# A change to a kernel

A Trainium2 kernel in Tile. Each change is traced through the code before it is run; then its result is given, and at the end why.

## The inputs

From the reference program:

~~~python
D_MODEL = 1024
BATCH = 1
SEQ = 512
DEPTH = 2
N_A_LAYERS = DEPTH // 2
N_B_LAYERS = DEPTH - N_A_LAYERS
HEAD_DIM = 64
MIX_WIDTH = D_MODEL
MEM_HEADS = 4
MEM_WIDTH = MEM_HEADS * HEAD_DIM
MAIN_WIDTH = MIX_WIDTH - MEM_WIDTH
CHUNK = 128
A_GROUPS = 6
A_GROUP_DIM = MAIN_WIDTH // A_GROUPS
FOX_HEADS = MAIN_WIDTH // HEAD_DIM
Q_BLOCK = 128
N_MEM = 256
D_FF = -(-8 * D_MODEL // (3 * 256)) * 256
RMS_EPS = 1e-6
LN_EPS = 1e-5
FORGET_BIAS = 4.0
kernel_name = "yoco_gmlp_fox_memory_hybrid"
_drawn_inputs = setup_inputs
def setup_inputs(seed: int = 0) -> dict:
    key = jax.random.key(seed)
    ks = jax.random.split(key, 24)
    f32 = jnp.float32
    def dense(k, shape, fan_in):
        return jax.random.normal(k, shape, f32) * (fan_in ** -0.5)
    def gain(k, shape):
        return 1.0 + 0.05 * jax.random.normal(k, shape, f32)
    x = jax.random.normal(ks[0], (BATCH, SEQ, D_MODEL), f32)
    mem = jax.random.normal(ks[1], (BATCH, N_MEM, D_MODEL), f32)
    w_shared_kv = jnp.concatenate([
        dense(ks[19], (D_MODEL, 2 * MAIN_WIDTH), D_MODEL),
        0.1 * dense(ks[20], (D_MODEL, FOX_HEADS), D_MODEL)], axis=-1)
    return {
        'x': x,
        'mem': mem,
        'ln_mix_pre': gain(ks[2], (DEPTH, D_MODEL)),
        'ln_mix_post': gain(ks[3], (DEPTH, D_MODEL)),
        'ln_ffn_pre': gain(ks[4], (DEPTH, D_MODEL)),
        'ln_ffn_post': gain(ks[5], (DEPTH, D_MODEL)),
        'ln_mem': gain(ks[6], (DEPTH, D_MODEL)),
        'w_mem_kv': dense(ks[7], (DEPTH, D_MODEL, 2 * MEM_WIDTH), D_MODEL),
        'w_out': dense(ks[8], (DEPTH, MIX_WIDTH, D_MODEL), MIX_WIDTH),
        'w_ffn_gate': dense(ks[9], (DEPTH, D_MODEL, D_FF), D_MODEL),
        'w_ffn_up': dense(ks[10], (DEPTH, D_MODEL, D_FF), D_MODEL),
        'w_ffn_down': dense(ks[11], (DEPTH, D_FF, D_MODEL), D_FF),
        'w_in_a': dense(ks[12], (N_A_LAYERS, D_MODEL, 2 * MAIN_WIDTH + MEM_WIDTH), D_MODEL),
        'w_spatial': dense(ks[13], (N_A_LAYERS, A_GROUPS, CHUNK, CHUNK), CHUNK),
        'b_spatial': 1.0 + 0.05 * jax.random.normal(ks[14], (N_A_LAYERS, A_GROUPS, CHUNK), f32),
        'ln_v_g': gain(ks[15], (N_A_LAYERS, MAIN_WIDTH)),
        'ln_v_b': 0.02 * jax.random.normal(ks[16], (N_A_LAYERS, MAIN_WIDTH), f32),
        'ln_shared': gain(ks[17], (D_MODEL,)),
        'w_shared_kv': w_shared_kv,
        'b_forget': FORGET_BIAS + 0.1 * jax.random.normal(ks[18], (FOX_HEADS,), f32),
        'w_in_b': dense(ks[21], (N_B_LAYERS, D_MODEL, MAIN_WIDTH + MEM_WIDTH), D_MODEL),
    }
def setup_inputs(seed=0):
    import zlib
    import numpy as np
    out = dict(_drawn_inputs(seed))
    spreads = {}
    factors = {'ln_mem': 5.18,
     'ln_v_b': 5.969,
     'b_forget': 28.472,
     'b_spatial': 2.788,
     'ln_v_g': 4.021,
     'ln_shared': 8.0}
    for name, (base, spread) in spreads.items():
        noise = np.random.default_rng([zlib.crc32(name.encode()), seed]).standard_normal(out[name].shape)
        drawn = base * np.exp(spread * noise) if base else spread * noise
        out[name] = jnp.asarray(drawn.astype(out[name].dtype))
    for name, factor in factors.items():
        out[name] = (out[name] * factor).astype(out[name].dtype)
    return out
~~~

## The kernel

This version passes the check below. Parts that the changes do not touch are left out, as marked.

~~~python
from contextlib import ExitStack, contextmanager
import concourse.bass as bass
import concourse.tile as tile
from concourse import mybir
from concourse._compat import with_exitstack
F32 = mybir.dt.float32
F32R = mybir.dt.float32r
BF16 = mybir.dt.bfloat16
AF = mybir.ActivationFunctionType
ALU = mybir.AluOpType
AX = mybir.AxisListType
PSUM = bass.MemoryType.PSUM
P = 128
T = 512
D = 1024
KT = 8
TB = T // P
NMEM = 256
MAIN = 768
NG = 6
HID = 22
HEADS = 12
MH = 4
RMS_EPS = 1e-6
LN_EPS = 1e-5
NEG = -1.0e30
WIDE = 256 + HEADS
G_MIX_PRE, G_MIX_POST, G_FFN_PRE, G_FFN_POST, G_MEM, G_SHARED = 0, 2, 4, 6, 8, 10
HALVES = ((0, 256), (256, 512))
FULL = (0, 512)
RA, R0, RB, R1, U0 = (0.6,0.4,0.25,0.45,6)
ORDER = (6, 7, 0, 1, 2, 3, 4, 5)
@with_exitstack
def hybrid(ctx: ExitStack, tc: tile.TileContext, i: dict, out: bass.AP):
    nc = tc.nc
    cp = ctx.enter_context(tc.tile_pool(name="const", bufs=1))
    ap = ctx.enter_context(tc.tile_pool(name="acts", bufs=36))
    yp = ctx.enter_context(tc.tile_pool(name="plain", bufs=12))
    tp = ctx.enter_context(tc.tile_pool(name="temps", bufs=4))
    wp = ctx.enter_context(tc.tile_pool(name="weights", bufs=4))
    sp = ctx.enter_context(tc.tile_pool(name="small", bufs=8))
    pp = ctx.enter_context(tc.tile_pool(name="psum", bufs=3, space=PSUM))
    dp = ctx.enter_context(tc.tile_pool(name="scratch", bufs=1, space=bass.MemoryType.DRAM))
    n_of = {}
    last_load, last_exp, last_split, last_hi, last_turn = [None], [None], [None], [None], [None]
    def name(s):
        n_of[s] = n_of.get(s, 0) + 1
        return f"{s}_{n_of[s]}"
    def act(s, dt=F32R, shape=(P, T)):
        return ap.tile(list(shape), dt, tag="a", name=name(s))
    def plain(s, shape=(P, T), dt=F32):
        return yp.tile(list(shape), dt, tag="y", name=name(s))
    def prob(s, shape=(P, T)):
        return tp.tile(list(shape), F32, tag="p", name=name(s), bufs=6)
    def temp(s, shape=(P, T), tag="t", bufs=4, dt=F32):
        return tp.tile(list(shape), dt, tag=tag, name=name(s), bufs=bufs)
    def small(s, n=4, dt=F32):
        return sp.tile([P, n], dt, tag=f"s{n}", name=name(s))
    def ps(tag, shape=(P, T), s="ps"):
        return pp.tile(list(shape), F32, tag=tag, name=name(s), bufs=2 if tag == "tr" else 3)
    V, A, PE, G = nc.vector, nc.scalar, nc.tensor, nc.gpsimd
    idle = temp("idle", dt=BF16)
    V.memset(idle, 0.0)
    o = ps("tr", s="idle")
    for _ in range(11):
        PE.matmul(o, idle[:, :P], idle, start=True, stop=True)
    gains = cp.tile([P, 11 * 8 + 8], F32, name="gains")
    nc.scalar.dma_start(gains, i["gains"])
    def gain(block, k):
        c = block * KT + k
        return gains[:, c : c + 1]
    ident = cp.tile([P, P], F32, name="ident")
# ... lines 73 to 76 left out
    tri = cp.tile([P, T], F32R, name="tri")
    G.affine_select(out=tri, in_=tmp, pattern=[[1, T]], compare_op=ALU.is_ge,
                    fill=0.0, base=0, channel_multiplier=-1)
    ident_b = cp.tile([P, P], BF16, name="ident_b")
# ... lines 81 to 85 left out
    neg = cp.tile([P, P], BF16, name="neg")
    V.tensor_copy(neg, neg_f[:, :P])
    avg = cp.tile([P, 1], F32, name="avg")
    V.memset(avg, 1.0 / D)
    mhalf = cp.tile([P, 4], F32, name="mhalf")
    V.memset(mhalf, -0.5)
    rms_eps = cp.tile([P, 1], F32, name="rms_eps")
    V.memset(rms_eps, RMS_EPS)
    early = cp.tile([P, 1], F32, name="early")
    A.activation(early, avg, AF.Copy, scale=2.0)
    def pair_of_parts(n=512, aside=False):
        if aside:
            return act("whi"), act("wlo")
        return tuple(wp.tile([P, 2 * WIDE], F32R, tag=t, name=name("w" + t), bufs=8)[:, :n] for t in ("hi", "lo"))
    def cut(pair, w):
        return [(pair[0][:, d : d + w], pair[1][:, d : d + w]) for d in range(0, pair[0].shape[1], w)]
    def raw_tile():
        return wp.tile([P, 1024], F32, tag="raw", name=name("raw"), bufs=4)
    def load(dst, src):
        last_load[0] = nc.sync.dma_start(dst, src)
        credit[1] += credit[0]
        while credit[1] >= 1:
            credit[1] -= 1
            sums_ahead()
    def loaded(src):
        raw = raw_tile()
        load(raw, src)
        return raw
    two_sums, to_sum, credit = {}, [], [0, 0]
    def order_of_sums(layer):
        gates = lambda m: [("w_gate", layer, m)]
        ups = lambda m: [("w_up", layer, m)]
        downs = lambda k: [("w_down", layer, k), ("w_down", layer, k + 2)]
        for k0 in range(2, 22, 4):
            to_sum.extend(gates(k0) + (downs(k0 - 4) if k0 > 2 else []) + ups(k0) + gates(k0 + 2) + ups(k0 + 2))
    def sums_ahead():
        if to_sum:
            w, layer, m = to_sum.pop(0)
            both = two_sums[w, layer, m] = dp.tile([P, 1040], F32, tag=name("sums"), name=name("sums"))[:, :1024]
# ... lines 125 to 135 left out
    def sums_of(*key):
        while key not in two_sums:
            sums_ahead()
        return two_sums[key]
    def prepared(src, shape, eng=None):
        raw = wp.tile([P, 1024], F32, tag="raw", name=name("raw"), bufs=4)
        n = shape[0] * shape[1]
        dst = raw[:, :n].rearrange("p (a b) -> p a b", a=src.shape[1]) if len(src.shape) == 3 else raw[:, :n]
        load(dst, src)
        return weight_parts(raw, shape, eng)
    def weight_parts(raw, shape, eng=None):
        n = shape[0] * shape[1]
        parts = []
        for d in range(0, n, 512):
            pair = pair_of_parts(min(512, n - d))
            split(raw[:, d : min(d + 512, n)], *pair, eng)
            parts += cut(pair, shape[1])
        return parts
    def moving_pair(src, aside=False):
        raw = wp.tile([P, 1024], F32, tag="raw", name=name("raw"), bufs=4)
        load(raw.rearrange("p (m c) -> p m c", m=4), src)
        four = raw.rearrange("p (m k c) -> p m k c", m=4, k=2)
        parts = []
        for x in range(2):
            hi, lo = (t.rearrange("p (m c) -> p m c", m=4) for t in pair_of_parts(aside=aside))
            split(four[:, :, x, :], hi, lo)
            parts.append((hi, lo))
        return parts
    def out_weights(layer, kp, dh, aside=False):
        return moving_pair(i["w_out"][layer, 4 * dh : 4 * dh + 4, :, 256 * kp : 256 * kp + 256]
                           .rearrange("m p c -> p m c"), aside)
    def down_weights(layer, k, dh, aside=False):
        return moving_pair(i["w_down"][layer, 4 * dh : 4 * dh + 4, :, k : k + 2, :]
                           .rearrange("m p k c -> p m (k c)"), aside)
    def token_products(o, x, w, tb, start, stop):
        c = slice(tb * P, (tb + 1) * P)
        mm3(o.rearrange("p (m c) -> p m c", c=P), (x[0][:, c], x[1][:, c]), w, start, stop)
    def mm3(o, w, x, start, stop, more=False):
        PE.matmul(o, w[0], x[0], start=start, stop=False, skip_group_check=more)
        PE.matmul(o, w[0], x[1], start=False, stop=False, skip_group_check=more)
        return PE.matmul(o, w[1], x[0], start=False, stop=stop, skip_group_check=more)
# ... lines 177 to 179 left out
        def step(b, k):
            return mm3(outs[b], ws[b][k], (xs[k][0][:, c0:c1], xs[k][1][:, c0:c1]), k == 0, k == nk - 1)
# ... lines 182 to 191 left out
    def queue(blocks):
        fs, loads = [], {}
        for load, some in blocks:
            loads.setdefault(max(len(fs) - 3, 0), []).append(load)
            fs += some
        def run(n):
            for f in (*loads.get(n, ()), fs[n]):
                f()
        return [lambda n=n: run(n) for n in range(len(fs))]
    def take(pieces, n):
        some = pieces[:n]
        del pieces[:n]
        return some
    @contextmanager
    def behind(*some):
        with ExitStack() as stack:
            for x in some:
                stack.enter_context(tc.issue_after(x.ins))
            yield
    def later(src_dst):
        with tc.issue_after(last_load[0].ins):
            for dst, src in src_dst:
                nc.sync.dma_start(dst, src)
    def split(src, hi, lo, eng=None):
        last_hi[0] = A.copy(hi, src)
        last_split[0] = last_hi[0], (eng or V).tensor_sub(lo, src, hi)
    def scaled_parts(src, g, hi, lo):
        last_hi[0] = A.activation(hi, src, AF.Copy, scale=g)
        V.scalar_tensor_tensor(out=lo, in0=src, scalar=g, in1=hi, op0=ALU.mult, op1=ALU.subtract)
    def broadcast(r4, tbs, o, c0):
        for tb in tbs:
            PE.transpose(o[:, tb * P - c0 : (tb + 1) * P - c0], r4[:, tb : tb + 1].to_broadcast([P, P]), ident)
    def rsqrt(dst, src, n):
        G.tensor_tensor(out=dst, in0=src, in1=mhalf[:, :n], op=ALU.pow)
    class Norm:
        def __init__(self, width=T):
            self.r4 = small("r4")
            self.acc, self.width = None, width
        def add(self, src):
            if self.acc is None:
                self.acc = temp("acc", tag="acc", bufs=2)
                A.activation(self.acc, src, AF.Square)
            else:
                sq = temp("sq")
                A.activation(sq, src, AF.Square)
                V.tensor_add(self.acc, self.acc, sq)
        def finish(self, cols):
            c0, c1 = cols
            tbs = range(c0 // P, c1 // P)
            t0, t1 = c0 // P, c1 // P
            st = ps("tr", (P, 4), s="st")
            for tb in tbs:
                some = self.sums(tb, cols)
                for n, sq in enumerate(some):
                    PE.matmul(st[:, tb : tb + 1], sq, avg, start=n == 0, stop=n == len(some) - 1)
            v = small("var")
            V.tensor_scalar_add(v[:, t0:t1], st[:, t0:t1], RMS_EPS)
            rsqrt(self.r4[:, t0:t1], v[:, t0:t1], t1 - t0)
        def sums(self, tb, cols):
            return [self.acc[:, c + tb * P : c + (tb + 1) * P] for c in range(0, T, self.width)]
        def spread(self, cols, dst=None):
            c0, c1 = cols
            rb = ps("tr", (P, c1 - c0), s="rb")
            broadcast(self.r4, range(c0 // P, c1 // P), rb, c0)
            if dst is None:
                return rb
            V.tensor_copy(dst[:, c0:c1], rb)
    class PairNorm(Norm):
        def __init__(self):
            self.r4 = small("r4")
            self.sq = {}
        def pair(self, j, cols):
            c0, c1 = cols
            self.sq[j, cols] = prob("sq", (P, 2, 256))
            A.activation(self.sq[j, cols], h[:, 2 * j : 2 * j + 2, c0:c1], AF.Square)
            if j:
                V.tensor_add(self.sq[0, cols], self.sq[0, cols], self.sq[j, cols])
            if j == KT // 2 - 1:
                one, two = (self.sq[0, cols][:, x, :] for x in range(2))
                V.tensor_add(one, one, two)
        def sums(self, tb, cols):
            return [self.sq[0, cols][:, 0, tb * P - cols[0] : (tb + 1) * P - cols[0]]]
    h = cp.tile([P, KT, T], F32, name="h")
    rbc = cp.tile([P, T], F32, name="rbc")
    def normed_parts(block, k, cols, hi, lo):
        c0, c1 = cols
        scaled_parts(h[:, k, c0:c1], gain(block, k), hi[:, c0:c1], lo[:, c0:c1])
    def parts(s):
        return [(act(f"{s}hi"), act(f"{s}lo")) for _ in range(KT)]
    mem_kv = []
    rmem = cp.tile([P, NMEM], F32, name="rmem")
    r4m = cp.tile([P, 2], F32, name="r4m")
    def load_mem():
        tiles = [plain("mem", (P, 2, NMEM)) for _ in range(KT // 2)]
        for k2, t in enumerate(tiles):
            nc.sync.dma_start(t, i["mem"][:, 2 * k2 : 2 * k2 + 2, :])
        return tiles
    def mem_sums(memt):
        norm = Norm(NMEM)
        for t in memt:
            norm.add(t.rearrange("p a b -> p (a b)"))
        return norm
    def rows(j):
        return slice(64 * j, 64 * j + 64), slice(64 - 64 * j, 128 - 64 * j)
    def stacked(f, cols, q, eng=None):
        c0, c1 = cols
        for j in range(2):
            own, other = rows(j)
            A.copy(q[j][own, c0:c1], f[own, c0:c1])
            (eng or V).tensor_sub(q[j][other, c0:c1], f[own, c0:c1], q[j][own, c0:c1])
    def mem_key_weights(layer):
        return [prepared(i["w_mem_k"][layer, m], (KT, P)) for m in range(2)]
    def mem_inputs(layer, memt):
        xs = []
        for k in range(KT):
            t = act("mparts", shape=(P, 2, NMEM))
            scaled_parts(memt[k // 2][:, k % 2, :], gain(G_MEM + layer, k), t[:, 0, :], t[:, 1, :])
            xs.append((t[:, 0, :], t[:, 1, :]))
        return xs
    def mem_project(layer, xs, wk):
        keys = []
        wv = [prepared(i["w_mem_v"][layer, kh], (4, 256)) for kh in range(2)]
        for m in range(2):
# ... lines 315 to 317 left out
            for j in range(2):
                own, other = rows(j)
                both = act("memk", shape=(P, 2, NMEM))
                A.copy(both[own, 0, :], kf[own, :])
                V.tensor_sub(both[own, 1, :], kf[own, :], both[own, 0, :])
                if layer:
                    G.dma_start(both[other, :, :].bitcast(F32), both[own, :, :].bitcast(F32))
                else:
                    A.copy(both[other, 0, :], kf[own, :])
                    V.tensor_sub(both[other, 1, :], kf[own, :], both[own, 0, :])
                keys.append(both)
# ... lines 329 to 340 left out
    def store(src, mixed, m):
        mixed[m] = act("mixedhi"), act("mixedlo")
        split(src, *mixed[m])
    joined = {}
    def join(o, mixed, m, j):
        own, _ = rows(j)
        if j == 0:
            mixed[m] = act("mixedhi"), act("mixedlo")
            f = joined[m] = temp("f", tag="acc", bufs=2)
        else:
            f = temp("f")
        A.copy(f[:64, :], o[64:, :])
        V.tensor_add(joined[m][own, :], o[:64, :], f[:64, :])
        if j:
            return lambda: split(joined[m], *mixed[m])
    class Softmax:
        def __init__(self):
            self.nmx, self.sm = small("nmx"), small("sm")
            self.p, self.tr = {}, {}
        def weigh(self, tb, lg, p):
            c = slice(tb, tb + 1)
            V.reduce_max(out=self.nmx[:, c], in_=lg, axis=AX.X, negate=True)
            last_exp[0] = A.activation(p, lg, AF.Exp, bias=self.nmx[:, c], accum_out=self.sm[:, c])
            self.p[tb] = p
        def norm(self, tb):
            if tb % 2:
                return
            V.reciprocal(self.sm[:, tb : tb + 2], self.sm[:, tb : tb + 2])
            for x in (tb + 1, tb):
                V.tensor_scalar_mul(self.p[x], self.p[x], self.sm[:, x : x + 1])
        def turn(self, n, pieces):
            tr = ps("tr", s="tr")
            hi, lo = temp("pT", dt=F32R), temp("pT", dt=F32R)
            for at, src in enumerate(pieces):
                PE.transpose(tr[:, at * P : (at + 1) * P], src, ident)
            w = len(pieces) * P
            split(tr[:, :w], hi[:, :w], lo[:, :w])
            last_turn[0] = last_hi[0]
            self.tr[n] = hi, lo
    class MemHead(Softmax):
        def __init__(self, layer, pr, j, q, dst):
            super().__init__()
            self.kv, self.pr, self.j, self.q, self.dst = mem_kv[layer], pr, j, q[pr], dst
            self.blocks = (0, 1)
        def logits(self, tb):
            if tb % 2:
                self.two = prob("mp", (P, 2, NMEM))
            lg = ps("lg", (P, NMEM), s="mlg")
            c = slice(tb * P, (tb + 1) * P)
            q, k = self.q[self.j], self.kv[0][2 * self.pr + self.j]
            PE.matmul(lg, q[:, c], k[:, 0, :], start=True, stop=False)
            PE.matmul(lg, q[:, c], k[:, 1, :], start=False, stop=True)
            self.weigh(tb, lg, self.two[:, tb % 2, :])
        def transpose(self, b):
            self.turn(b, [self.p[tb][:, b * P : (b + 1) * P] for tb in range(TB)])
        def values(self, b):
            if b == 0:
                self.o = ps("lg", s="mo")
            v = self.kv[1][b][:, 2 * self.pr + self.j, :, :].rearrange("p a b -> p (a b)")
            for n, part in enumerate(self.tr[b]):
                PE.matmul(self.o, v, part, start=(b, n) == (0, 0), stop=(b, n) == (1, 1))
            if b == 1:
                return join(self.o, self.dst, 6 + self.pr, self.j)
    class FoxHead(Softmax):
        TURNS = ((0,), (1, 3), (2,))
        def __init__(self, pr, j, vals, dst):
            super().__init__()
            self.pr, self.j, self.vals, self.dst = pr, j, vals, dst
            self.blocks = (0, 1, 2)
        def logits(self, tb):
# ... lines 411 to 413 left out
            lg = ps("lg", s="lg")
            PE.matmul(lg[:, :n], qa[:, c], ka[:, :n], start=True, stop=False)
            PE.matmul(lg[:, :n], qc[:68, c], kc[:68, :n], start=False, stop=False)
            PE.matmul(lg[:, c], ident_b, neg, start=False, stop=True)
            if tb:
                self.room = prob("p")
            if tb == 2:
                self.beside = self.room
            at = 384 if tb == 0 else 0
            self.weigh(tb, lg[:, :n], (self.beside if tb == 0 else self.room)[:, at : at + n])
        def transpose(self, b):
            self.turn(b, [self.p[tb][:, sb * P : (sb + 1) * P] for sb in self.TURNS[b] for tb in range(sb, TB)])
        def values(self, b):
# ... lines 427 to 429 left out
            for sb in self.TURNS[b]:
                n = T - sb * P
                v = self.vals[:, sb, self.j, :, :].rearrange("p a b -> p (a b)")
                for x, part in enumerate(self.tr[b]):
                    PE.matmul(self.o[:, sb * P :], v, part[:, at : at + n],
                              start=(sb, x) == (0, 0), stop=(sb, x) == (2, 1))
# ... lines 436 to 438 left out
    def attend(heads, before={}, between={}):
        steps = ("T0", "S3", "F0", "T1", "S2", "N3", "F1", "V0", "S1", "N2", "T2", "F2", "S0", "N1", "V1", "N0",
                 "F3", "V2", "F4")
        r, late = None, []
        for n, u in enumerate(list(heads) + [None]):
            more = list(between.get(n, ()))
# ... lines 445 to 447 left out
            for what in steps:
                x = int(what[1])
                if what[0] == "F":
                    for f in late + ahead[:1] + more[done : due[x]]:
                        f()
                    late, ahead = [], ahead[1:]
                    done = due[x]
                elif what[0] in "SN":
                    if u:
                        (u.logits if what[0] == "S" else u.norm)(x)
                elif r and x in r.blocks:
                    rest = (r.transpose if what[0] == "T" else r.values)(x)
                    if rest:
                        late.append(rest)
            assert not ahead
            r = u
        for f in late:
            f()
    def mem_heads(layer, q, mixed):
        heads = [MemHead(layer, pr, j, q, mixed) for pr in range(2) for j in range(2)]
        return heads
    def layer_a():
# ... lines 470 to 472 left out
        raws = [wp.tile([P, 1024], F32, tag="raw", name=name("raw"), bufs=4) for _ in range(4)]
        def some_weights(raw, src, half, parts, w):
            c = slice(512 * half, 512 * half + 512)
            last_load[0] = nc.sync.dma_start(raw[:, c], src[:, c])
            pair = pair_of_parts()
            split(raw[:, c], *pair)
            parts.extend(cut(pair, w))
        def query_weights(m, half):
            some_weights(raws[m], i["w_a_q"][m], half, wq[m], P)
        def first_value_weights(n):
            some_weights(raws[2 + n // 2], i["w_a_v"][0, n // 2], n % 2, w0, 256)
        def tokens(k):
            nc.sync.dma_start(h[:, k, :], i["x"][:, k, :])
            normed_parts(G_MIX_PRE, k, FULL, *a[k])
        def first_values(k):
            for tk in range(TB):
                c = slice(tk * P, (tk + 1) * P)
                mm3(first_sums[tk // 2][:, tk % 2, :], (a[k][0][:, c], a[k][1][:, c]), w0[k],
                    k == 0 and tk % 2 == 0, k == KT - 1, True)
        def queries(m, k):
            mm3(outs[m], wq[m][k], a[k], k == 0, k == KT - 1)
# ... lines 494 to 523 left out
            def load():
                for kh in range(2):
                    w.extend(prepared(i["w_a_v"][j, kh], (4, 256)))
            def piece(tk, kh):
                if kh == 0:
                    o.append(ps("mm", (P, 256), s="v"))
                c = slice(tk * P, (tk + 1) * P)
                for k in range(4 * kh, 4 * kh + 4):
                    mm3(o[tk], (a[k][0][:, c], a[k][1][:, c]), w[k], k == 0, k == KT - 1)
                if kh:
                    if tk % 2 == 0:
                        vg[j, tk // 2] = plain("vg", (P, 2, 256))
                    A.activation(vg[j, tk // 2][:, tk % 2, :], o[tk], AF.Copy, scale=pre.r4[:, tk : tk + 1])
            return load, [lambda tk=tk, kh=kh: piece(tk, kh) for tk in range(TB) for kh in range(2)]
        with tc.tile_pool(name="sgu", bufs=1) as lp:
            bsp = lp.tile([P, NG, P], F32, name="bsp")
# ... lines 540 to 572 left out
            vrows = lp.tile([2 * NG, P], F32, name="vrows")
            vcols = lp.tile([P, 2 * NG], F32, name="vcols")
# ... lines 575 to 577 left out
            wsf = wp.tile([P, 1024], F32, tag="raw", name="wsf", bufs=4)
# ... lines 579 to 585 left out
            def spatial_parts():
                for g in range(0, NG, 2):
                    both = wp.tile([P, 2 * WIDE], F32R, tag="hi" if g else "lo", name=name("whi"), bufs=8)[:, :512] \
                        .rearrange("p (a b c) -> p a b c", a=2, b=2)
                    split(wsf[:, g * P : (g + 2) * P].rearrange("p (a c) -> p a c", a=2), both[:, :, 0, :], both[:, :, 1, :])
                    ws.extend(both[:, n] for n in range(2))
            def spatial_bias():
                o = ps("tr", (P, 2 * NG), s="vcols")
                PE.transpose(o, vrows, ident[: 2 * NG, : 2 * NG])
                V.tensor_copy(vcols, o)
# ... lines 596 to 607 left out
            mv = lp.tile([P, TB, 2], F32, name="mv")
# ... lines 609 to 611 left out
            def gate_weights(n):
                while len(wu) < min(n, NG):
                    wu.append(prepared(i["w_a_u"][len(wu)], (KT, P)))
            def gate_piece(k):
                if k == 0:
                    gate_weights(1)
                    gate.append(ps("mm"))
                mm3(gate[0], wu[0][k], a[k], k == 0, k == KT - 1)
            def gate_inputs(m):
                gate_weights(m + 2)
                [o] = group([wu[m]], a, FULL, ["lg"]) if m else gate
                us.append(plain("u"))
                V.tensor_mul(us[m], o, rbc)
                A.activation(us[m], us[m], AF.Gelu_apprx_tanh)
# ... lines 626 to 633 left out
            def stats():
                for tk in range(TB):
                    st = sp.tile([P, 3, 6], F32, tag="bn", name=name("bn"))
                    for j in range(3):
                        V.bn_stats(out=st[:, j, :], in_=vg[j, tk // 2][:, tk % 2, :])
                    V.bn_aggr(out=mv[:, tk, :], in_=st)
                V.tensor_scalar_add(rv, mv[:, :, 1], LN_EPS)
                rsqrt(rv, rv, 4)
                V.scalar_tensor_tensor(out=nb, in0=mv[:, :, 0], scalar=-1.0, in1=rv, op0=ALU.mult, op1=ALU.mult)
# ... lines 643 to 656 left out
            def spatial(g):
                t = temp("s", (P, TB, P))
                c = slice((g % 2) * P, (g % 2 + 1) * P)
                for tp2 in range(2):
                    o = ps("mm", (P, 2, 2, P), s="s")
                    hi, lo = vp[g // 2, tp2]
                    for n in range(2):
                        PE.matmul(o[:, n], hi[:, n, c], ws[g], start=True, stop=False)
                        PE.matmul(o[:, n, 1, :], lo[:, n, c], ws[g][:, 0, :], start=False, stop=True)
                    two = t[:, 2 * tp2 : 2 * tp2 + 2, :]
                    V.scalar_tensor_tensor(out=two, in0=o[:, :, 0, :], scalar=vcols[:, g : g + 1],
# ... lines 668 to 693 left out
    def tail_of(xs, load, ys, eps=None, last=False, turned_sign=False):
# ... lines 695 to 697 left out
        def tail(tb, halfway=None, ahead=None):
            if not ws:
                for dh in range(2):
                    for kp in range(nk // 2):
# ... lines 702 to 708 left out
            for n, (dh, m0, m1) in enumerate(at):
# ... lines 710 to 722 left out
                if n == len(at) - 1:
                    V.scalar_tensor_tensor(out=v[:, c], in0=one, scalar=run, in1=eps[:, c] if eps is not None else rms_eps,
                                           op0=ALU.add, op1=ALU.add)
                elif n:
# ... lines 727 to 744 left out
    def turned(ys, k, tbs, out):
        for n, tb in enumerate(tbs):
            PE.transpose(out[:, n * P : (n + 1) * P], ys[tb][k // 4][:, k % 4 * P : (k % 4 + 1) * P], ident)
    def residual(o, k, cols, post):
        c0, c1 = cols
        V.scalar_tensor_tensor(out=h[:, k, c0:c1], in0=o, scalar=gain(post, k), in1=h[:, k, c0:c1],
                               op0=ALU.mult, op1=ALU.add)
    def out_part(layer, mixed):
        ys = [[None] * 2 for _ in range(TB)]
        def block(dh):
            w, o = [], []
            def load():
                for kp in range(2):
                    w.extend(out_weights(layer, kp, dh))
            def piece(tb, n):
                if n == 0:
                    o.append(ps("mm", s="y"))
                for k in range(2 * n, 2 * n + 2):
                    token_products(o[tb], mixed[ORDER[k]], w[k], tb, k == 0, k == 3)
                if n == 1:
                    ys[tb][dh] = plain("y")
                    A.copy(ys[tb][dh], o[tb])
            return load, [lambda tb=tb, n=n: piece(tb, n) for tb in range(TB) for n in range(2)]
        return ys, [block(dh) for dh in range(2)]
    def mix_tail(layer, mixed, ys):
        return tail_of([mixed[k] for k in ORDER[4:]], lambda kp, dh, aside: out_weights(layer, 2 + kp, dh, aside), ys)
    def boundary(phase, post, pre, nnorm, dst, block, evac, scaled=None):
        tail, ys, tail_split = phase
        h0, h1 = HALVES
        xs = {} if scaled is not None else parts("xs")
        def turn(half, pairs):
            cols = HALVES[half]
            c0, c1 = cols
            for j in pairs:
                tr = ps("tr", s="yt")
                for x in range(2):
                    turned(ys, 2 * j + x, (2 * half, 2 * half + 1), tr[:, 256 * x : 256 * x + 256])
                for x in range(2):
                    residual(tr[:, 256 * x : 256 * x + 256], 2 * j + x, cols, post)
                    if scaled is None:
                        normed_parts(pre, 2 * j + x, cols, *xs[2 * j + x])
                if scaled is not None:
                    scaled[j, half] = plain("hs", (P, 2, 256))
                    for x in range(2):
# ... lines 789 to 793 left out
        def inputs(half):
            if scaled is not None:
                return [tuple(t[:, k % 2, :] for t in xs[k // 2, half]) for k in range(KT)]
            c0, c1 = HALVES[half]
            return [tuple(t[:, c0:c1] for t in xs[k]) for k in range(KT)]
        for tb in range(3):
            tail(tb)
        turn(0, range(2))
        tail(3, lambda: turn(0, (2,)), lambda: turn(0, (3,)))
        with behind(*tail_split[0]):
            ws = [block(n) for n in range(4)]
        outs = group(ws, inputs(0), h0, ["mm", "lg"] * 2, lag=4,
                     after={3: lambda: turn(1, range(2)), 5: lambda: turn(1, range(2, 4))})
        nnorm.finish(h0)
        def evacuate(outs=outs):
            nnorm.spread(h0, dst)
            evac(outs, h0)
        outs = group(ws[:2], inputs(1), h0, ["mm", "lg"], after={1: evacuate})
        nnorm.finish(h1)
        outs += group(ws[2:], inputs(1), h0, ["mm", "lg"])
        def close():
            nnorm.spread(h1, dst)
            evac(outs, h1)
        return xs, close
    def pair_parts(s, src, room=None):
        hi, lo = room or [act(f"{s}{n}", shape=(P, 2, 256)) for n in ("hi", "lo")]
        split(src, hi, lo)
        return hi, lo
    def combined(xs, scaled, xp):
        t3, d2, t4 = [], [], []
        for j in range(2):
            b11, b12, b21, b22 = (scaled[x] for x in ((j, 0), (j, 1), (j + 2, 0), (j + 2, 1)))
            V.tensor_sub(b11, b11, b12)
            V.tensor_sub(b12, b22, b12)
            t3.append(pair_parts("t3", b12))
            V.scalar_tensor_tensor(out=b22, in0=b11, scalar=-1.0, in1=b22, op0=ALU.mult, op1=ALU.subtract)
            d2.append(pair_parts("d2", b22))
            V.scalar_tensor_tensor(out=b21, in0=b22, scalar=-1.0, in1=b21, op0=ALU.mult, op1=ALU.subtract)
            t4.append(pair_parts("t4", b21, [xp.tile([P, 2, 256], F32R, tag="t4", name=name("t4")) for _ in range(2)]))
        def end():
            for j in range(2):
                split(scaled[j, 0], *xs[j, 1])
        halves = lambda pairs: [tuple(t[:, x, :] for t in p) for p in pairs for x in range(2)]
        quadrant = lambda j, half: halves([xs[j, half], xs[j + 1, half]])
        return (quadrant(0, 0), halves(t3), quadrant(2, 0), halves(d2), halves(t4), quadrant(2, 1), quadrant(0, 1)), end
    last_sum = [None, None]
    kept = []
    class Seven:
        def __init__(self, xs, w, layer, m, tag, rows, late=False):
            self.xs, self.tag, self.rows, self.late = xs, tag, rows, late
            both = loaded(sums_of(w, layer, m))
            raw = loaded(i[w][layer, m])
            self.a11, self.a12 = raw[:, :512], raw[:, 512:]
            self.s3, self.t = both[:, :512], both[:, 512:]
            self.a22 = temp("a22")
            nc.sync.dma_start(self.a22, i[w][layer, m + 1, :, 512:])
        def parts(self, src):
            pair = pair_of_parts()
            split(src, *pair)
            return pair
        def sums(self):
            tag = self.tag
            self.x, self.p = ps(tag, s="x"), ps(tag, (P, 256), s="a")
            self.q = ps(tag, (P, 256), s="e")
            self.s1, self.s2 = prob("s1"), prob("s2")
            self.w1 = self.parts(self.a11)
            self.w2 = self.parts(self.a12)
            V.tensor_add(self.a11, self.t, self.a11)
            V.tensor_add(self.a12, self.a11, self.a12)
        def product(self, o, w, n, more=False):
            for k, w in enumerate(cut(w, P)):
                mm3(o, w, self.xs[n][k], k == 0 and not more, k == KT // 2 - 1, more)
        def run(self, what):
            left, right = (slice(*c) for c in HALVES)
            s1, s2 = self.s1, self.s2
            if what == 1:
                self.product(self.p, self.w1, 0)
                A.copy(s1[:, left], self.p)
            elif what == 2:
                self.product(self.x[:, left], self.w2, 2)
                if not self.late:
                    V.tensor_add(s1[:, left], self.x[:, left], s1[:, left])
            elif what == 3 and self.late:
                self.product(self.x[:, right], self.parts(self.a12), 5)
            elif what == 3:
                self.product(self.p, self.parts(self.a12), 5, True)
                last_sum[0] = A.copy(s1[:, right], self.p)
            elif what == 4:
                self.product(self.q, self.parts(self.a22), 4, True)
                last_sum[1] = V.tensor_add(s2[:, left], self.q, s2[:, left])
            elif what == 5:
                self.product(self.p, self.parts(self.t), 6, True)
                A.copy(s1[:, right], self.p)
                V.tensor_add(s2[:, right], s1[:, right], s2[:, right])
            elif what == 6:
                self.product(self.p, self.parts(self.a11), 3, True)
                A.copy(s2[:, left], self.p)
            else:
                self.product(self.q, self.parts(self.s3), 1)
                A.copy(s2[:, right], self.q)
        def end(self):
            self.rows(1, self.s2)
            if self.late:
                V.tensor_add(self.s1, self.x, self.s1)
            self.rows(0, self.s1)
    def sevens(pair, plain_first, pending):
        if not plain_first:
            for n, make in enumerate(pair):
                if n and pending:
                    pending.pop()()
                u = make()
                u.sums()
                for n in (1, 7, 6, 2, 5, 4, 3):
                    u.run(n)
                u.end()
            return
        us = []
        for make in pair:
            us.append(make())
            us[-1].sums()
            for n in (1, 2, 3):
                us[-1].run(n)
        for some in ((7, 6), (4, 5)):
            for u in us:
                for n in some:
                    u.run(n)
        for u in us:
            u.end()
    def seven_forms(u0, u1, room):
        left, right = (slice(*c) for c in HALVES)
        t = temp("t3", tag="acc", bufs=2)
        V.tensor_sub(t[:, left], u1[:, right], u0[:, right])
        V.tensor_sub(u0[:, right], u0[:, left], u0[:, right])
        pairs = [(act("fhi"), act("flo")) for _ in range(3)]
        split(u0, *pairs[0])
        split(u1, *pairs[1])
        V.scalar_tensor_tensor(out=t[:, right], in0=u0[:, right], scalar=-1.0, in1=u1[:, right],
                               op0=ALU.mult, op1=ALU.subtract)
        split(t, *pairs[2])
        V.scalar_tensor_tensor(out=u1[:, left], in0=t[:, right], scalar=-1.0, in1=u1[:, left],
                               op0=ALU.mult, op1=ALU.subtract)
        split(u1[:, left], *room)
        half = lambda n, c: tuple(x[:, c] for x in pairs[n])
        return (half(0, left), half(2, left), half(1, left), half(2, right), tuple(room), half(1, right), half(0, right))
    class Down:
        def __init__(self, layer, k, forms):
            self.forms, self.w = forms, {}
            some = lambda dh: i["w_down"][layer, 4 * dh : 4 * dh + 4, :, k : k + 2, :].rearrange("m p k c -> p m (k c)")
            part = lambda dh, x: i["w_down"][layer, 4 * dh : 4 * dh + 4, :, k + x, :].rearrange("m p c -> p m c")
            four = lambda t: t.rearrange("p (m kc) -> p m kc", m=4)
            raw, both = raw_tile(), raw_tile()
            a22 = temp("a22").rearrange("p (m c) -> p m c", c=P)
            view = lambda t, x: four(t)[:, :, x * P : (x + 1) * P]
            load(both, sums_of("w_down", layer, k))
            load(four(raw), some(0))
            nc.sync.dma_start(a22, part(1, 1))
            self.a = view(raw, 0), view(raw, 1), view(both, 1), a22
            self.s3 = view(both, 0)
        def split(self, n, src):
            self.w[n] = pair_of_parts()
            split(src, *(t.rearrange("p (m c) -> p m c", c=P) for t in self.w[n]))
        def first(self):
            a11, a12, a21, a22 = self.a
            self.split(0, a11)
            self.split(1, self.s3)
            self.split(2, a12)
        def others(self, n):
            a11, a12, a21, a22 = self.a
            if n == 3:
                V.tensor_add(a11, a21, a11)
                self.split(3, a11)
            elif n == 4:
                self.split(4, a22)
            elif n == 5:
                V.tensor_add(a12, a11, a12)
                self.split(5, a12)
            else:
                self.split(6, a21)
    def down_sevens(layer, k0, forms, ys, ahead):
        ds = [Down(layer, k0, forms[0])]
        ds[0].first()
        with behind(*last_sum):
            ds.append(Down(layer, k0 + 2, forms[1]))
            ds[1].first()
        p, q = ([ps(tag, s=s) for tag in ("mm", "lg")] for s in ("p", "q"))
        start, end = k0 == 2, k0 == 14
        if start:
            kept[:] = [ps("tr", s="x") for _ in range(2)]
        x = kept
        def product(o, n, kps=(0, 1), more=False, last=True):
            for t in range(2):
                c = slice(t * P, (t + 1) * P)
                for kp in kps:
                    d = ds[kp]
                    mm3(o[t], tuple(part[:, c] for part in d.forms[n]), d.w[n],
                        kp == 0 and not more, kp == 1 and last, more or o is x)
        def give(o, half, dh):
            for t in range(2):
                y = ys[2 * half + t][dh]
                V.tensor_add(y, o[t], y)
        def weights(n):
            with behind(*last_sum):
                for d in ds:
                    d.others(n)
        product(p, 0, (0,))
        product(q, 1, (0,))
        product(x, 2, (0,), more=not start)
        product(p, 0, (1,))
        give(p, 0, 0)
        product(q, 1, (1,))
        give(q, 1, 1)
        weights(3)
        product(p, 3, more=True)
        give(p, 0, 1)
        product(x, 2, (1,), more=not start, last=end)
        if end:
            give(x, 0, 0)
        weights(6)
        product(p, 6, more=True)
        give(p, 1, 1)
        weights(4)
        product(q, 4, more=True)
        give(q, 0, 1)
        weights(5)
        ahead()
        product(p, 5, more=True)
        give(p, 1, 0)
    def feed_forward(layer, phase, xp, meanwhile=None):
# ... lines 1022 to 1024 left out
        def hidden(gate, up, f, cols):
            c0, c1 = cols
            n = c1 - c0
            gr = temp("gr")
            V.tensor_mul(gr[:, :n], gate, rb[:, c0:c1])
            s = temp("silu")
            A.activation(s[:, :n], gr[:, :n], AF.Silu)
            ff = temp("f")
            V.tensor_mul(ff[:, :n], up, s[:, :n])
            split(ff[:, :n], f[0][:, c0:c1], f[1][:, c0:c1])
        gates = [None, None]
        def gate_rows(row, g):
            V.tensor_mul(g, g, rb)
            A.activation(g, g, AF.Silu, scale=-1.0 if row else 1.0)
            gates[row] = g
        def up_rows(row, u):
            if row:
                V.scalar_tensor_tensor(out=u, in0=u, scalar=-1.0, in1=gates[1], op0=ALU.mult, op1=ALU.mult)
            else:
                V.tensor_mul(u, u, gates[0])
            if fs:
                split(u, *fs[len(fs) - 2 + row])
            elif row:
                gates[1] = u
            else:
                x = len(forms)
                forms.append(seven_forms(u, gates[1], [t[:, x, :] for t in rest]))
        fs = [(act("fhi"), act("flo")) for _ in range(2)]
        def first(n):
            return prepared(i["w_up" if n % 2 else "w_gate"][layer, n // 2], (KT, P))
        def evac_first(outs, cols):
            for m in range(2):
                hidden(outs[2 * m], outs[2 * m + 1], fs[m], cols)
# ... lines 1058 to 1072 left out
        def seven(m, n):
            return Seven(xs, "w_up" if n else "w_gate", layer, m, "lg" if n else "mm", up_rows if n else gate_rows, m == 2)
        def make_ahead(m, n):
            u = seven(m, n)
            made[m, n] = lambda: u
        pending = []
        credit[0] = R1 if layer else R0
        for gi, (k0, k1) in enumerate(groups):
# ... lines 1081 to 1088 left out
            if gi == len(groups) - 1:
# ... lines 1090 to 1096 left out
                return tail_of(fs, lambda kp, dh, aside, k0=k0: down_weights(layer, k0 + 2 * kp, dh, aside), ys, eps,
                               layer == 1, True)
            pending.append(lambda k0=k0, k1=k1, forms=forms:
                           down_sevens(layer, k0, forms, ys, lambda: make_ahead(k1, 1)))
    def layer_b(phase, fp):
# ... lines 1102 to 1105 left out
        def queries(m, o, cols):
            c0, c1 = cols
            f = qs[m] if m < 6 else temp("q")
            V.scalar_tensor_tensor(out=f[:, c0:c1], in0=o, scalar=0.125, in1=rbc[:, c0:c1],
                                   op0=ALU.mult, op1=ALU.mult)
            if m >= 6:
                stacked(f, cols, qm[m - 6])
        first = (6, 7, 0, 1)
        def evac_first(outs, cols):
            for m, o in zip(first, outs):
                queries(m, o, cols)
# ... lines 1117 to 1119 left out
        split_vals = [fp.tile([P, TB, 2, 2, 64], F32R, name=f"vals{n}") for n in range(2)]
        keys, vals, s_act = [], {}, []
        def shared_inputs(k0, k1):
            for k in range(k0, k1):
                s_act.append((act("shi"), act("slo")))
                normed_parts(G_SHARED, k, FULL, *s_act[k])
        def pair_block(src, xs, use):
            w, o = [], []
            def load():
                w.extend(prepared(src, (KT, P)))
            def piece(n):
                if n == 0:
                    o.append(ps("mm", s="qk"))
                for k in range(2 * n, 2 * n + 2):
                    mm3(o[0], w[k], xs[k], k == 0, k == KT - 1)
                if n == 3:
                    use(o[0])
            return load, [lambda n=n: piece(n) for n in range(4)]
        def query_block(m):
            return pair_block(i["w_b_q"][m], a, lambda o: queries(m, o, FULL))
        def key_block(m):
            def use(o):
                keys.append(act("k", F32))
                V.tensor_mul(keys[m], o, rbc)
            return pair_block(i["w_k"][m], s_act, use)
        wf = wp.tile([P, KT, HEADS], F32, tag="wf", name="wf", bufs=1)
        bf = cp.tile([P, HEADS], F32, name="bf")
        def fsmall(s, dt=F32):
            return sp.tile([P, TB, HEADS], dt, tag="fs", name=name(s), bufs=10)
# ... lines 1149 to 1165 left out
            def load():
                for kh in range(2):
                    w.extend(prepared(i["w_v"][j, kh], (4, 256)) if j else wide_weights(kh))
# ... lines 1169 to 1217 left out
        cc = tp.tile([P, T], F32R, tag="acc", name="cc", bufs=2)
        ch, cl, nh, nl = (cc[32 * n : 32 * n + HEADS, :] for n in range(4))
        A.copy(ch, cs[:HEADS, :])
        V.tensor_sub(cl, cs[:HEADS, :], ch)
        A.activation(nh, ch, AF.Copy, scale=-1.0)
# ... lines 1223 to 1227 left out
        def pair_split(pr):
            pair["q"], pair["k"] = pair_of_parts(), pair_of_parts()
            split(qs[pr], *pair["q"])
            split(keys[pr], *pair["k"])
        def head_parts(u, n):
            own, other = rows(u.j)
            qc, kc = qcs[n % 2], kcs[n % 2]
            u.parts = qa, qc, ka, kc = act("qa"), qc, act("ka"), kc
            (qh, ql), (kh, kl) = pair["q"], pair["k"]
            for dst, src in ((qa[own, :], qh), (qa[other, :], ql), (ka[own, :], kh), (ka[other, :], kh),
                             (qc[:64, :], qh), (kc[:64, :], kl)):
                nc.sync.dma_start(dst.bitcast(F32), src[own, :].bitcast(F32))
            nc.sync.dma_start(qc[66:68, :].bitcast(F32), cc[n : n + 33 : 32, :].bitcast(F32))
            nc.sync.dma_start(kc[64:66, :].bitcast(F32), cc[64 + n : 64 + n + 33 : 32, :].bitcast(F32))
        heads, before = [], {}
# ... lines 1243 to 1245 left out
            def values(u=u):
                for t2 in range(2):
                    src = vals[u.pr // 2, t2][:, :, (u.pr % 2) * P : (u.pr % 2 + 1) * P]
                    dst = u.vals[:, 2 * t2 : 2 * t2 + 2]
                    split(src.rearrange("p a (b c) -> p a b c", b=2), dst[:, :, :, 0, :], dst[:, :, :, 1, :])
# ... lines 1251 to 1258 left out
        for n, c in zip(range(8, 13), (1, 3, 4, 4, 4)):
            between[n] = between.get(n, []) + take(more, c)
        assert not fill and not more
        attend(heads, before, between)
        credit[0] = 0
# ... lines 1264 to 1267 left out
    def memory():
        xs = mem_inputs(1, load_mem())
        yield
        mem_kv.append(mem_project(1, xs, mem_key_weights(1)))
        yield
    gain_rows = []
    def end_gains():
        yield
        for dh in range(2):
            o = ps("tr", s="gr")
            for m in range(4):
                PE.transpose(o[:, m * P : (m + 1) * P],
                             gain(G_FFN_POST + 1, 4 * dh + m).to_broadcast([P, P]), ident)
            gain_rows.append(plain("gr"))
            A.copy(gain_rows[dh], o)
        yield
    with tc.tile_pool(name="ffn0", bufs=4) as xp:
        phase = feed_forward(0, phase, xp, memory())
    with tc.tile_pool(name="fox", bufs=1) as fp:
        phase = layer_b(phase, fp)
    with tc.tile_pool(name="ffn1", bufs=4) as xp:
        tail, ys, _ = feed_forward(1, phase, xp, end_gains())
    def give(tb, order, final=False):
        c = slice(tb * P, (tb + 1) * P)
        for n, some in enumerate(order):
            tr = ps("tr" if n < 2 else ("mm", "lg")[n - 2], s="yt")
            for x, k in enumerate(some):
                turned(ys, k, (tb,), tr[:, x * P : (x + 1) * P])
            k0, k1 = some[0], some[-1] + 1
            if final:
                to = h[:, k0:k1, c]
                V.tensor_add(to, tr[:, : (k1 - k0) * P].rearrange("p (a b) -> p a b", b=P), to)
            else:
                for x, k in enumerate(some):
                    residual(tr[:, x * P : (x + 1) * P], k, (c.start, c.stop), G_FFN_POST + 1)
            (nc.scalar if final and n == 3 else nc.sync).dma_start(out[:, k0:k1, c], h[:, k0:k1, c])
    for tb in range(TB):
        parts = iter((range(4), range(4, 8)))
        done = lambda: give(tb - 1, (next(parts),))
        tail(tb, done if tb == TB - 1 else None)
        for some in parts if tb else ():
            give(tb - 1, (some,))
    give(TB - 1, (range(4, 6), range(2), range(6, 8), range(2, 4)), True)
def _blocks(w):
    k, m = w.shape
    return w.reshape(k // P, P, m // P, P).transpose(2, 1, 0, 3)
def _moving(w):
    m = w.shape[1]
    return w.reshape(2, 4, P, m // 256, 256).transpose(3, 0, 2, 1, 4)
def kernel(**inputs):
# ... lines 1318 to 1353 left out
    aps = {n[3:]: nc.dram_tensor(n, a.shape, mybir.dt.from_np(a.dtype), kind="ExternalInput").ap()
           for n, a in arrays.items()}
    out = nc.dram_tensor("out", (P, KT, T), F32, kind="ExternalOutput").ap()
# ... lines 1357 to 1362 left out
~~~

## The check

Each version is built for the chip and then run in the instruction-level simulator with its race detector on. The run must end, and the outputs must be finite and agree with the reference within bounds. A version can fail by a data race, a semaphore race, a deadlock, NaN or inf, wrong values, a read of memory that it has not written, or a refusal by the build. The simulator fills memory that was never written with NaN and refuses most reads of bytes that still belong to an earlier tile. Tile gives a tile its slot at its first write; tiles of one tag take their slots in the order in which the code first writes them, while other ready work may be reordered; a deadlock over slots is found when the kernel is built.

## Change 1, to the kernel above

~~~diff
--- before.py
+++ after.py
@@ -853,8 +853,8 @@
             return pair
         def sums(self):
             tag = self.tag
-            self.x, self.p = ps(tag, s="x"), ps(tag, (P, 256), s="a")
-            self.q = ps(tag, (P, 256), s="e")
+            self.x, self.p = ps(tag, (P, 256), s="x"), ps(tag, (P, 256), s="a")
+            self.q = ps(tag, s="e")
             self.s1, self.s2 = prob("s1"), prob("s2")
             self.w1 = self.parts(self.a11)
             self.w2 = self.parts(self.a12)
@@ -868,33 +868,33 @@
             s1, s2 = self.s1, self.s2
             if what == 1:
                 self.product(self.p, self.w1, 0)
-                A.copy(s1[:, left], self.p)
+                A.copy(self.x, self.p)
             elif what == 2:
-                self.product(self.x[:, left], self.w2, 2)
-                if not self.late:
-                    V.tensor_add(s1[:, left], self.x[:, left], s1[:, left])
+                self.product(self.x, self.w2, 2, True)
+                A.copy(s1[:, left], self.x)
             elif what == 3 and self.late:
-                self.product(self.x[:, right], self.parts(self.a12), 5)
+                self.beside = ps("tr", (P, 256), s="b")
+                self.product(self.beside, self.parts(self.a12), 5)
+                A.copy(s1[:, right], self.beside)
             elif what == 3:
                 self.product(self.p, self.parts(self.a12), 5, True)
                 last_sum[0] = A.copy(s1[:, right], self.p)
             elif what == 4:
-                self.product(self.q, self.parts(self.a22), 4, True)
-                last_sum[1] = V.tensor_add(s2[:, left], self.q, s2[:, left])
+                self.product(self.q[:, left], self.parts(self.a22), 4, True)
+                last_sum[1] = V.tensor_add(s2, self.q, s2)
             elif what == 5:
                 self.product(self.p, self.parts(self.t), 6, True)
-                A.copy(s1[:, right], self.p)
-                V.tensor_add(s2[:, right], s1[:, right], s2[:, right])
+                A.copy(self.q[:, right], self.p)
             elif what == 6:
                 self.product(self.p, self.parts(self.a11), 3, True)
                 A.copy(s2[:, left], self.p)
             else:
-                self.product(self.q, self.parts(self.s3), 1)
-                A.copy(s2[:, right], self.q)
+                self.product(self.q[:, left], self.parts(self.s3), 1)
+                A.copy(s2[:, right], self.q[:, left])
         def end(self):
             self.rows(1, self.s2)
             if self.late:
-                V.tensor_add(self.s1, self.x, self.s1)
+                V.tensor_add(self.s1[:, 256:], self.p, self.s1[:, 256:])
             self.rows(0, self.s1)
     def sevens(pair, plain_first, pending):
         if not plain_first:
~~~

### Trace

1. The hunks, in order.
   - `sums`: `self.x` shrinks to `(P, 256)` and `self.q` grows to a full `(P, T)` tile. Both keep the tag "mm" or "lg", which has 3 buffers of one bank each.
   - `run(1)`: the copy of `self.p` goes to PSUM tile `self.x` instead of `s1[:, left]`.
   - `run(2)`: the product goes onto all of `self.x` with `more=True`; ScalarE then copies it to `s1[:, left]`.
   - `run(3)` late: a new tile `self.beside` of tag "tr", copied into `s1[:, right]`.
   - `run(4)`: the product goes to `self.q[:, left]`; the add spans all 512 columns of `self.q` and `s2`.
   - `run(5)`: `self.p` is copied to `self.q[:, right]`; the writes of `s1[:, right]` and the add to `s2[:, right]` are gone.
   - `run(7)`: `self.q[:, left]` is computed and copied to `s2[:, right]`.
   - `end`, late: adds `self.p` to `s1[:, 256:]`.

2. Operand legality. `A.copy(self.x, self.p)` and `A.copy(self.q[:, right], self.p)` read and write fp32 PSUM from ScalarE, which is allowed with 4-byte dtypes. `V.tensor_add(s2, self.q, s2)` has one PSUM input and one SBUF input. `V.tensor_add(self.s1[:, 256:], self.p, ...)` also has one PSUM input. All are legal. A full `q` of 512 fp32 is 2 KiB, exactly one bank, and PSUM tiles were already padded to a bank, so no extra space is taken.

3. Does the seed in `self.x` survive `run(2)`? `product(self.x, self.w2, 2, True)` calls `mm3` with `start` equal to `k == 0 and not more`, which is False. The Trainium skill's PSUM page says that engine writes neither set nor clear written bits, and that a matmul without the first flag accumulates only where the bit is set. The seed M1 is kept only if an earlier matmul left bits set in columns 0 to 255 of that bank.
   - Previous Seven users of a tag: `x` and `p` write columns 0:256, and `q` starts on `left`. Those bits stay set.
   - `down_sevens` takes `ps(tag, s=s)` with `d.w[n]`, 512 wide, so all columns get set.
   - `spatial` does start its second half with `start=True` at `o[:, n]`, n = 1, which leaves columns 0:256 clear on an "mm" bank. `out_part` then uses "mm" with full-width products and `k == 0` starts, four tiles per `dh`, more than the three buffers. Those set all bits again.
   - `FoxHead.logits` can leave only 128 columns set on "lg". `boundary` follows, with groups over "mm" and "lg" on 256 columns; the body of `group` is left out.
   No printed line shows a clear bit at `x`. It rests on those earlier users and is a risk, but not a shown fault.

4. The order 1, 7, 6, 2, 5, 4, 3, non-late. Write M1 to M7 for the products.
   - 1: p = M1, x = M1.
   - 7: q.left = M7, s2.right = M7.
   - 6: p = M1+M6, s2.left = p.
   - 2: x = M1+M2, s1.left = x.
   - 5: p = M1+M6+M5, q.right = p.
   - 4: q.left = M7+M4; the add gives s2.left = M1+M6+M7+M4 and s2.right = M7+M1+M6+M5.
   - 3: p gains M3 and s1.right = p.
   These four quadrants equal the old ones. The old `run(5)` added `s1[:, right]` into `s2[:, right]`; here q.right carries it. `run(5)` writes `q[:, right]` before `run(4)` reads it, and Tile orders them by data dependence. ScalarE's write of q.right and TensorE's writes of q.left share a bank, which Tile serialises. This order is sound.

5. The order of `plain_first`. The code is `for n in (1, 2, 3)` for each unit, then `for some in ((7, 6), (4, 5))`. Per unit this gives 1, 2, 3, 7, 6, 4, 5. Is 5 before 4? It is not: the tuple is `(4, 5)`.
   - 1: p = M1, x = M1.
   - 2: x = M1+M2, s1.left = x.
   - 3, late: beside = M3, s1.right = M3.
   - 7: q.left = M7 is the first write of the tile `q`; s2.right = M7.
   - 6: p = M1+M6, s2.left = p.
   - 4: q.left = M7+M4, then `V.tensor_add(s2, self.q, s2)` reads `q[:, 0:512]`.
   - 5: p = M1+M6+M5, and only now `A.copy(self.q[:, right], self.p)`.
   At step 4 nobody has written columns 256 to 511 of this `q`: `run(7)` writes `left` only, and `run(5)` has not been issued in program order. Dependences follow program order, so the read comes before the copy on every schedule.

6. What do those bytes hold? `q` gets its slot at the first write in `run(7)`, in a bank that earlier 512-wide or 256-wide tiles used. Columns 256:512 still belong to an earlier tile, or were not written. The simulator refuses such a read. If it let it through, s2.right would be M7 plus stale data and would lack M1+M6+M5, since nothing re-adds q.right later: `end` calls `self.rows(1, self.s2)` directly.

7. Does the `plain_first` branch run? The call of `sevens` lies in the left-out part of `feed_forward`. The printed lines still show that it is meant for the late units. `seven(...)` passes `m == 2` as `late`, and in the old code `late` kept M3 apart in `x[:, right]` until `end`. That is needed only when 3 comes before 5: otherwise p would carry M3 into `s2[:, right]`. In the order 1, 7, 6, 2, 5, 4, 3 no separation is needed, as 3 is last. `order_of_sums` begins at k0 = 2, so the group with m = 2 exists in both layers. The new `end` with `self.p` for late units also presumes p without M3, which fits either order. The branch is very likely taken for m = 2.

8. The remaining place: `self.beside` in "tr" with 2 buffers. Its users in that phase are one late unit at a time, and each copy to `s1[:, right]` follows directly, which frees the slot. `kept` takes two "tr" tiles when `down_sevens` runs with `k0 == 2`; that call is appended to `pending` after the group's units. No cycle shows. `s1[:, right]` = M3, plus p = M1+M6+M5 at `end`, is right.

9. Weighing. The seeded `x` depends on written bits that the printed users leave set. The `plain_first` order is a certain fault where it runs: `run(4)` reads the right half of `q` before `run(5)` writes it. It is met at the first late unit in the first feed-forward, before any output can be compared. The forecast is a refused read of bytes that this tile never wrote.

Verdict before the run: it reads memory that it has not written, or goes out of bounds (chance of passing: 5 in 100).

### Result

The version read memory that it had not written, or went out of bounds.

~~~text
RuntimeError: Attempt to read data for psum tensor e_1_2557 (id: 119) accessed memory that's potentially conflicting with
  - y_39_2528 (line 60, id: 115)
~~~

## Trying a fix

Step 5 holds: `e_1_2557` is `self.q`, read whole by `run(4)` before `run(5)` writes its right half; the bytes there still conflict with the earlier PSUM tile `y_39_2528`. The repair must issue 5 before 4 in the `plain_first` order; the other printed order already does.

~~~diff
--- before.py
+++ after.py
@@ -914,5 +914,5 @@
             for n in (1, 2, 3):
                 us[-1].run(n)
-        for some in ((7, 6), (4, 5)):
+        for some in ((7, 6), (5, 4)):
             for u in us:
                 for n in some:
~~~

With 5 first, q.right holds M1+M6+M5 and q.left holds M7 before `run(4)` adds M4 and reads both halves, so every quadrant comes out as before the change. Tile counts stay the same, and `self.t` and `self.a22` are already loaded. The remaining risk is the seed in `self.x`: `run(2)` adds to it only if earlier matmuls left its written bits set. The printed users mostly do, but some tail and group lines are left out. Chance of passing: 84 in 100.

The patched version passed the check.

The pass confirms that issuing 5 before 4 for each unit cures the fault; the patched version was not run on a chip. The patch writes no wait by hand; Tile derives the waits from the new program order. It keeps the whole change, giving up only the old sequence of products 4 and 5. The "must" of the try is too strict: splitting the merged add again between `run(4)` and `run(5)` would also remove the early read (not run). The pass does not settle on which earlier matmuls the seed in `self.x` rests.

## Why change 1 failed

Most reads, a VectorE add's among them, are safe only if every column they take was written earlier in program order, since Tile's dependences keep that order and supply no missing write. The rule comes from the message and the code's order. In the passing kernel `q` was 256 wide and `run(5)` added into `s2[:, right]` itself, so either order was right. A chip would be harmed too (not run): by the code, the add would take an earlier tile's values and the missing sum would not be added later.

The trace in hindsight. Step 5 decided it, and step 6 named the consequence, an earlier tile's bytes. Step 9 says "bytes that this tile never wrote"; `run(5)` does write them, but after the read.

Step 7 inferred from `m == 2` and the late handling that the branch runs, because the call of `sevens` is left out; the message and the repair's single changed tuple bear it out. Step 3's doubt about the seed in `self.x` is shared by the patched version, which passed with it, so it did no harm in the simulator; on a chip it still rests on written bits left by earlier matmuls (not run).

To carry over. When an accumulation moves from one numbered step to another and a read is widened to take it in, run every order in which the steps are called and check that the new half is written before that read.
